# A change to a kernel

A Trainium2 kernel in Tile. Each change is traced through the code before it is run; then its result is given, and at the end why.

## The inputs

From the reference program:

~~~python
D_MODEL = 1024
BATCH = 1
SEQ = 512
DEPTH = 1
RET_HEADS = 4
RET_DV = D_MODEL // RET_HEADS
RET_DK = RET_DV // 2
RET_CHUNK = 128
SC_WIDTH = D_MODEL
CONV_WIDTH = 3
NSA_DH = 64
NSA_HEADS = D_MODEL // NSA_DH
NSA_KV_HEADS = 4
NSA_HPG = NSA_HEADS // NSA_KV_HEADS
CMP_BLOCK = 32
CMP_STRIDE = 16
CMP_HIDDEN = 256
SLC_BLOCK = 64
N_SELECT = 16
WINDOW = 512
Q_CHUNK = 64
D_FF = ((8 * D_MODEL // 3 + 127) // 128) * 128
N_BRANCH = 3
EPS = 1e-6
NEG = -1e30
FORCE = 1e6
RET_QK_W = RET_HEADS * RET_DK
RET_V_W = RET_HEADS * RET_DV
NSA_Q_W = NSA_HEADS * NSA_DH
NSA_KV_W = NSA_KV_HEADS * NSA_DH
IN_SPLITS = (RET_QK_W, RET_QK_W, RET_V_W, RET_V_W, SC_WIDTH, SC_WIDTH, SC_WIDTH,
             NSA_Q_W, 6 * NSA_KV_W, 3 * NSA_HEADS, N_BRANCH * D_MODEL)
IN_WIDTH = sum(IN_SPLITS)
IN_OFFSETS = tuple(np.cumsum(IN_SPLITS)[:-1].tolist())
DN_HEADS = 4
DN_HEAD_DIM = 128
DN_WIDTH = DN_HEADS * DN_HEAD_DIM
DN_QKV_WIDTH = 3 * DN_WIDTH
DN_CONV = 4
DN_CHUNK = 64
SWA_HEADS = 8
def setup_inputs(seed=0):
    out = dict(first_inputs(seed))
    for name, value in second_inputs(seed + 1).items():
        if name != "x":
            out[name + "_2"] = value
    return out
def setup_inputs(seed=0):
    import zlib
    import numpy as np
    out = dict(_drawn_inputs(seed))
    spreads = {}
    factors = {'ret_norm_w': 8.0,
     'nsa_cmp_pos': 8.0,
     'ffn_norm_w': 3.63,
     'attn_norm_2': 4.7,
     'dn_out_norm_2': 7.789,
     'swa_q_norm_2': 8.0,
     'swa_k_norm_2': 8.0,
     'swa_sinks_2': 64.0,
     'rel_bias_2': 21.542,
     'ffn_norm_2': 14.244}
    for name, (base, spread) in spreads.items():
        noise = np.random.default_rng([zlib.crc32(name.encode()), seed]).standard_normal(out[name].shape)
        drawn = base * np.exp(spread * noise) if base else spread * noise
        out[name] = __import__('jax').numpy.asarray(drawn.astype(out[name].dtype))
    for name, factor in factors.items():
        out[name] = (out[name] * factor).astype(out[name].dtype)
    return out
~~~

## The kernel

This version passes the check below. Parts that the changes do not touch are left out, as marked.

~~~python
import math
from contextlib import ExitStack
import numpy as np
import concourse.bass as bass
import concourse.tile as tile
from concourse import mybir
F32 = mybir.dt.float32
F32R = mybir.dt.float32r
I32 = mybir.dt.int32
AF = mybir.ActivationFunctionType
OP = mybir.AluOpType
AX = mybir.AxisListType
T = 512
NT = 4
D = 1024
KD = 8
FF = 2816
NF = FF // 128
# ... lines 19 to 28 left out
V_KG = V_QG + 1
V_PK = V_KG + 1
V_PV = V_PK + 16
V_N = V_PV + 16
R_RET = 0
R_DNO = 1024
# ... lines 35 to 37 left out
R_N = R_DT + 4
def _f(a):
    return np.ascontiguousarray(a, dtype=np.float32)
def _tiles(w):
    k, n = w.shape
    return np.ascontiguousarray(w.reshape(k // 128, 128, n // 128, 128).transpose(2, 1, 0, 3))
# ... lines 44 to 77 left out
        same = (p[:, None] // (2 * b)) == (cols[None] // (2 * b))
# ... lines 79 to 104 left out
def nsa_head(j, s):
    p, i = divmod(j, 4)
    return 8 * p + 4 * s + i
def prep(i):
    i = {k: np.asarray(v) for k, v in i.items()}
    a = {}
    a["xT"] = np.ascontiguousarray(i["x"][0].T.reshape(KD, 128, T).transpose(1, 0, 2))
# ... lines 112 to 114 left out
    for n, k in (("rq", 512), ("rk", 512), ("rv", 1024), ("rg", 1024), ("sb", 1024), ("sc", 1024), ("sx", 1024),
                 ("nq", 1024), ("kc", 256), ("vc", 256), ("ks", 256), ("vs", 256), ("kw", 256), ("vw", 256),
# ... lines 117 to 119 left out
    perm = np.concatenate([np.arange(64) + 64 * nsa_head(j, s) for j in range(8) for s in range(2)])
    a["w_kcvc"] = _tiles(np.concatenate([o["kc"], o["vc"]], 1))
    a["w_kswk"] = _tiles(np.concatenate([o["ks"], o["kw"]], 1))
    a["w_nq"] = _tiles(o["nq"][:, perm])
    a["w_rqk"] = _tiles(np.concatenate([o["rq"], o["rk"]], 1))
    a["w_sc"] = np.ascontiguousarray(np.stack([_tiles(o["sc"]), _tiles(o["sx"]), _tiles(o["sb"])], 1))
    a["w_mg"] = _tiles(o["mg"])
    a["w_vs"] = _blocks(o["vs"], [256])[0]
    a["w_vw"] = _blocks(np.concatenate([o["vw"], o["ng"]], 1), [304])[0]
    a["w_rv"] = np.stack(_blocks(o["rv"], [256] * 4))
# ... lines 130 to 136 stand in the diff
    a["w_fd"] = _tiles(i["w_ffn_down"][0])
    a["cw1"] = np.ascontiguousarray(i["nsa_cmp_w1"][0].reshape(2, 16, 128, 256).transpose(0, 2, 1, 3))
    a["cw2"] = np.ascontiguousarray(i["nsa_cmp_w2"][0].reshape(2, 2, 128, 64).transpose(2, 0, 1, 3))
    a["cw2"] = np.concatenate([a["cw2"], a["cw2"]], 3)
    w = i["w_in_2"][0]
    qkv, z, ba, sq, sk, sv, gt = np.split(w, [1536, 2048, 2056, 2568, 2696, 2824], axis=1)
    a["x_qkv"] = _tiles(qkv)
    p2 = np.concatenate([np.arange(64) + 64 * h for j in range(4) for h in (j, 4 + j)])
    a["x_sqk"] = _tiles(np.concatenate([sq[:, p2], sk], 1))
    a["x_zb"] = np.stack(_blocks(np.concatenate([sv, ba, z], 1), [324, 324]))
    a["x_gt"] = _tiles(gt)
    a["x_bd"] = _tiles(i["w_branch_dn_2"][0])
    a["x_bs"] = _tiles(i["w_branch_swa_2"][0])
    a["x_wo"] = _tiles(i["w_out_2"][0])
    a["x_gu"] = np.ascontiguousarray(np.stack([_tiles(i["w_gate_2"][0]), _tiles(i["w_up_2"][0])], 1))
    a["x_dn"] = _tiles(i["w_down_2"][0])
    pos = i["nsa_cmp_pos"][0].reshape(2, 16, 128)
# ... lines 154 to 159 left out
    v += [pos[0].T, pos[1].T]
    a["vecs"] = np.ascontiguousarray(np.concatenate(v, 1))
    a["rows"] = np.concatenate([i["ret_norm_w"][0], i["dn_out_norm_2"][0], i["swa_sinks_2"][0], i["dn_a_log_2"][0],
# ... lines 163 to 165 left out
    for k, names in enumerate(C_SETS):
# ... lines 167 to 170 left out
class Kern:
    def __init__(self, tc, A, out, ctx, dbg=None):
        self.tc, self.nc, self.A, self.out, self.dbg = tc, tc.nc, A, out, dbg or {}
        P = lambda n, b, **k: ctx.enter_context(tc.tile_pool(name=n, bufs=b, **k))
        self.cp = P("consts", 1)
        self.up = P("units", 16)
        self.wp = P("weights", 2)
        self.sp = P("work", 2)
        self.pp = P("psum", 2, space=bass.MemoryType.PSUM)
        self.dp = P("scratch", 1, space=bass.MemoryType.DRAM)
        self.last = self.first = None
    def unit(self, dt=F32, shape=(128, 4, 512)):
        return self.up.tile(list(shape), dt, name="u")
    def units(self, n, dt=F32):
        ts = [self.unit(dt) for _ in range((n + 3) // 4)]
        return lambda k, c=slice(None): ts[k // 4][:, k % 4, c]
    def ps(self, kind, bufs):
        return self.pp.tile([128, 512], F32, name=kind, bufs=bufs)
    def psg(self):
        return self.ps("g", 2)
    def pss(self):
        return self.ps("s", 2)
    def pst(self):
        return self.ps("t", 2)
    def tmp(self, n=512, tag="w"):
        return self.sp.tile([128, 512], F32, name=tag, bufs={"w": 5, "st": 3, "sm": 2, "PT": 2}[tag])[:, :n]
    def small(self, name, n, bufs=2, dt=F32):
        return self.sp.tile([128, n], dt, name=name, bufs=bufs)
    def after(self, ins, dep):
        if dep is not None:
            self.tc.add_manual_dep(ins.ins, dep.ins.name,
                                   mybir.DependencyInfo(mybir.DependencyClass.NoSync, mybir.DependencyReason.DATA),
                                   reason="keeps its place")
        return ins
    def load(self, dst, src, dep=None):
        return self.after(self.nc.gpsimd.dma_start(dst, src), dep)
# ... lines 207 to 211 left out
    def const(self, n):
        s, o, k = C_OFF[n]
        return self.consts[s][:, o:o + k]
    def load_consts(self, s):
        t = self.cp.tile([128, C_LEN[s] if s == 0 else max(C_LEN[1:])], F32, name="c0" if s == 0 else "c1")
        self.load(t[:, :C_LEN[s]], self.A[f"consts{s}"], self.last)
        self.consts[s] = t
    def mm(self, out, l, r, start, stop):
        self.last = self.nc.tensor.matmul(out, l, r, start=start, stop=stop)
        return self.last
    def split(self, hi, lo, src, scale=None):
        nc = self.nc
        if scale is None:
            nc.scalar.activation(hi, src, AF.Copy)
            nc.vector.tensor_sub(lo, src, hi.bitcast(F32))
# ... lines 227 to 233 stand in the diff
        n = int(np.prod(ap.shape[1:]))
# ... lines 235 to 247 stand in the diff
            for k in range(n):
                s = slice(k * 128, (k + 1) * 128)
                q = k0 + k
                self.mm(p, wh[:, s], xh(q), q == 0, False)
                self.mm(p, wh[:, s], xl(q), False, False)
                self.mm(p, wl[:, s], xh(q), False, q == nk - 1)
        return p
    def gemm_nat(self, w, n, xh, xl, evac):
        step = 1024 // n
        ch = []
        for k0 in range(0, KD, step):
            m = min(step, KD - k0)
            ch.append((k0, m) + self.weight(w[:, k0:k0 + m, :]))
        for t in range(NT):
            p = self.psg()
            for k0, m, wh, wl in ch:
                for k in range(m):
                    s = slice(k * n, (k + 1) * n)
                    q = k0 + k
                    ts = slice(t * 128, (t + 1) * 128)
                    self.mm(p[:, :n], xh(q, ts), wh[:, s], q == 0, False)
                    self.mm(p[:, :n], xh(q, ts), wl[:, s], False, False)
                    self.mm(p[:, :n], xl(q, ts), wh[:, s], False, q == KD - 1)
            evac(t, p)
    def rsqrt(self, v, n, name="rs"):
        nc = self.nc
        y = self.small(name + "y", n, 1, dt=I32)
        nc.vector.tensor_scalar(y, v.bitcast(I32), 1, None, op0=OP.logical_shift_right)
        nc.vector.tensor_scalar(y, y, -1.0, 1597463007.0, op0=OP.mult, op1=OP.add)
        y = y.bitcast(F32)
        a = self.small(name + "a", n, 1)
        r = self.small(name + "r", n)
# ... lines 280 to 299 left out
    def row_bcast(self, r, name="R"):
        p = self.ps("o", 1)
        for t in range(NT):
            self.nc.tensor.transpose(p[:, t * 128:(t + 1) * 128], r[:, t:t + 1].to_broadcast([128, 128]), self.ident)
        R = self.cp.tile([128, 512], F32, name=name)
        self.nc.vector.tensor_copy(R, p)
        return R
    def square_add(self, acc, k, x, scale=None):
        nc = self.nc
        sq = acc[0] if k == 0 else self.tmp(tag="sm")
        if scale is None:
            nc.scalar.activation(sq, x, AF.Square)
        else:
            nc.scalar.activation(sq, x, AF.Square, scale=scale)
        if k == KD - 1:
            acc.append(sq)
        elif k:
            nc.vector.tensor_add(acc[0], acc[0], sq)
    def accum(self, name="acc"):
        return [self.cp.tile([128, 512], F32, name=name)]
    def finish_norm(self, acc):
        nc = self.nc
        r = self.rsqrt(self.mean_eps(self.colsum(acc)), 4)
        self.set_norm(r)
    def set_norm(self, r):
        nc = self.nc
        self.r = self.cp.tile([128, 4], F32, name="rkeep")
        self.rh = self.cp.tile([128, 4], F32, name="rhkeep")
        nc.vector.tensor_copy(self.r, r)
        nc.vector.tensor_scalar(self.rh, r, 0.5, None, op0=OP.mult)
        self.R = self.row_bcast(r)
    def scaled(self, p, out=None):
        t = self.tmp() if out is None else out
        self.nc.vector.tensor_mul(t, p, self.R)
        return t
    def setup(self):
        nc, A = self.nc, self.A
        self.vecs = self.cp.tile([128, V_N], F32, name="vecs")
        nc.scalar.dma_start(self.vecs, A["vecs"])
# ... lines 339 to 345 stand in the diff
        acc = self.accum()
        for k in range(KD):
            self.split(xh(k), xl(k), x(k), self.vec(NORM1 + k))
        self.xh, self.xl = xh, xl
        self.consts = {}
        self.load_consts(0)
        self.load_consts(1)
        self.rows = self.cp.tile([128, R_N - R_DNO], F32, name="rows")
        self.load(self.rows, A["rows"][:, R_DNO:R_N].to_broadcast([128, R_N - R_DNO]))
        self.ident = self.const("ident")
        for k in range(KD):
            self.square_add(acc, k, x(k))
        self.finish_norm(acc)
        self.first = first
    def conv(self, dst, src, w, nt, stride, j):
        nc = self.nc
        nc.scalar.activation(dst, src, AF.Copy, scale=self.vec(w + (nt - 1) * stride + j))
# ... lines 363 to 376 stand in the diff
        gl = self.sp.tile([128, 2, 128], F32, name="zz", bufs=3)
        for hh in range(2):
            p = self.ps("o", 1)
            for i in range(16):
                self.mm(p[:, :128], w1[i // 8][:, i % 8, hh * 128:(hh + 1) * 128], blk[:, i, :], i == 0, i == 15)
            x = self.tmp(128)
            nc.scalar.activation(x, p[:, :128], AF.Copy)
            y = self.tmp(128)
            nc.vector.tensor_mul(y, x, x)
            nc.vector.tensor_scalar(y, y, 0.044715, 1.0, op0=OP.mult, op1=OP.add)
            nc.vector.tensor_mul(y, y, x)
            nc.scalar.activation(y, y, AF.Tanh, scale=math.sqrt(2.0 / math.pi))
            nc.vector.scalar_tensor_tensor(y, y, 1.0, x, op0=OP.add, op1=OP.mult)
            nc.vector.tensor_scalar(gl[:, hh, :], y, 0.5, None, op0=OP.mult)
# ... lines 391 to 461 stand in the diff
        q = self.tmp()
        nc.vector.scalar_tensor_tensor(q, p, 0.125, self.R, op0=OP.mult, op1=OP.mult)
        st = [self.sp.tile([128, 512], F32R, name="st", bufs=3) for s in range(2)]
        for s in range(2):
            rows, oth = slice(64 * s, 64 * s + 64), slice(64 - 64 * s, 128 - 64 * s)
# ... lines 467 to 555 stand in the diff
        for k in range(nk):
            p = self.pst()
            for t in range(NT):
                nc.tensor.transpose(p[:, t * 128:(t + 1) * 128], src(t, slice(k * 128, (k + 1) * 128)), self.ident)
            self.split(yh(k), yl(k), p)
        return yh, yl
    def ret_proj(self):
        nc, A = self.nc, self.A
        rot = self.unit(shape=(128, 2, 512))
        self.load(rot, A["rot"].rearrange("p (a c) -> p a c", a=2), self.last)
        nc.vector.tensor_mul(rot, rot, self.R[:, None, :].to_broadcast([128, 2, 512]))
        q, k = self.units(4), self.units(4)
        for j in range(8):
            p = self.gemm(A["w_rqk"][j], self.xh, self.xl)
            dst = q(j) if j < 4 else k(j - 4)
            b = self.tmp()
            nc.vector.tensor_mul(dst, p, rot[:, 0, :])
            nc.vector.tensor_mul(b[0:64], p[64:128], rot[64:128, 1, :])
            nc.vector.tensor_mul(b[64:128], p[0:64], rot[0:64, 1, :])
            nc.gpsimd.tensor_add(dst, dst, b)
        rv = [self.unit(shape=(128, 2, 1024)) for _ in range(2)]
        for h in range(RH):
            def ev(t, p):
                nc.scalar.activation(rv[t // 2][:, t % 2, h * 256:(h + 1) * 256], p[:, :256], AF.Copy, scale=self.r[:, t:t + 1])
            self.gemm_nat(A["w_rv"][h], 256, self.xh, self.xl, ev)
        self.rq, self.rk, self.rv = q, k, rv
    def ret_attn(self):
        nc, A = self.nc, self.A
        w = self.unit(shape=(128, 1024))
        self.load(w, A["rows"][:, R_RET:R_RET + 1024].to_broadcast([128, 1024]), self.last)
        nc.vector.tensor_scalar(w, w, 0.5, None, op0=OP.mult)
        self.ry = [self.unit(shape=(128, 2, 1024)) for _ in range(2)]
        for h in range(RH):
            dec = self.tmp()
            self.load(dec, A["decay"][:, h * 512:(h + 1) * 512], self.last)
            ST = self.unit()
            for k in range(NT):
                N = 512 - 128 * k
                S = self.pss()
# ... lines 595 to 597 left out
            def ev(t, p):
                y = self.ry[t // 2][:, t % 2, hc]
                nc.scalar.activation(y, p[:, :256], AF.Tanh, scale=self.rh[:, t:t + 1])
                nc.vector.scalar_tensor_tensor(y, y, 1.0, p[:, :256], op0=OP.add, op1=OP.mult)
                nc.gpsimd.tensor_mul(y, y, w[:, hc])
            self.gemm_nat(A["w_rg"][h], 256, self.xh, self.xl, ev)
            mv = self.sp.tile([128, 4, 2], F32, name="mv", bufs=2)
            for t in range(NT):
                O = self.pst()[:, :256]
# ... lines 607 to 613 left out
            v = self.small("rvv", 4)
            nc.vector.tensor_scalar(v, mv[:, :, 1], EPS, None, op0=OP.add)
            r = self.rsqrt(v, 4, "rt")
            nc.vector.tensor_mul(r, r, self.r)
            for t in range(NT):
                y = self.ry[t // 2][:, t % 2, hc]
                nc.scalar.activation(y, y, AF.Copy, scale=r[:, t:t + 1])
    def short_conv(self, n):
        nc, A = self.nc, self.A
        if n == 0:
            self.R2 = self.cp.tile([128, 512], F32, name="R2")
            nc.gpsimd.tensor_mul(self.R2, self.R, self.R)
            self.sch, self.scl = self.units(KD, F32R), self.units(KD, F32R)
        pc = self.gemm(A["w_sc"][n, 0], self.xh, self.xl)
        sc = self.tmp()
        nc.vector.tensor_mul(sc, pc, self.R2)
        px = self.gemm(A["w_sc"][n, 1], self.xh, self.xl)
        nc.vector.tensor_mul(sc, sc, px)
        c = self.tmp()
        self.conv(c, sc, V_SC, 3, 8, n)
        nc.gpsimd.tensor_mul(c, c, self.R)
        pb = self.gemm(A["w_sc"][n, 2], self.xh, self.xl)
        nc.vector.tensor_mul(c, c, pb)
        self.split(self.sch(n), self.scl(n), c)
    def gate(self, w):
        th = self.scaled(self.gemm(w, self.xh, self.xl))
        self.nc.scalar.activation(th, th, AF.Tanh, scale=0.5)
        return th
    def merge(self, gates, out_w, yh, yl, merged, first, nk=KD):
        nc = self.nc
        for n in range(KD):
            th = gates(n)
            p = self.gemm(out_w[n], yh, yl, nk)
            if first:
                nc.vector.scalar_tensor_tensor(merged(n), th, 1.0, p, op0=OP.add, op1=OP.mult)
# ... lines 649 to 659 stand in the diff
        acc = self.accum()
        acc2 = self.accum("R2") if scale is not None else None
        store = self.dp.tile([KD, 128, 512], F32, name=name)
        for n in range(KD):
            r = res(n)
            p = self.gemm(w[n], yh, yl, nk)
            nc.vector.tensor_add(r, r, p)
            self.split(xh(n), xl(n), r, norm(n))
            self.square_add(acc, n, r)
            if scale is not None:
                self.square_add(acc2, n, r, scale(n))
            nc.gpsimd.dma_start(store[n], r)
            self.dump(f"{name}_{n}", r)
        self.xh, self.xl = xh, xl
        return store, acc, acc2
    def reload(self, src):
        r = self.tmp(tag="st")
        self.load(r, src, self.last)
        return r
    def ffn1(self):
        nc, A = self.nc, self.A
        gh, gl = self.units(NF, F32R), self.units(NF, F32R)
        for n in range(NF):
            ta = self.scaled(self.gemm(A["w_fu"][n, 0], self.xh, self.xl))
            a = self.tmp()
            self.conv(a, ta, V_FC, 3, 44, n)
            th = ta
            nc.scalar.activation(th, a, AF.Tanh, scale=0.5)
            tv = self.scaled(self.gemm(A["w_fu"][n, 1], self.xh, self.xl))
            v = self.tmp()
            self.conv(v, tv, V_FC, 3, 44, NF + n)
            nc.vector.scalar_tensor_tensor(a, th, 1.0, a, op0=OP.add, op1=OP.mult)
            nc.gpsimd.tensor_mul(a, a, v)
            self.split(gh(n), gl(n), a, 0.5)
        return gh, gl
    def block1(self):
        A = self.A
        self.nsa_raw_keys()
        self.nsa_compress()
        self.nsa_keys()
# ... lines 700 to 721 stand in the diff
        fw2 = self.cp.tile([128, 8], F32, name="fw2")
        self.nc.vector.tensor_mul(fw2, self.vecs[:, NORM_FIN:NORM_FIN + 8], self.vecs[:, NORM2:NORM2 + 8])
        return self.stream(A["w_fd"], gh, gl, NF, lambda n: self.reload(x1[n]), lambda n: fw2[:, n:n + 1],
                           lambda n: self.vec(NORM_FIN + n), "x2")
    def entry2(self, acc, acc2):
        nc = self.nc
        r1 = self.rsqrt(self.mean_eps(self.colsum(acc), name="m1"), 4, "n1")
        m2 = self.small("m2", 4)
        nc.vector.tensor_mul(m2, r1, r1)
        nc.vector.scalar_tensor_tensor(m2, self.colsum(acc2)[:, :4], 1.0 / D, m2, op0=OP.mult, op1=OP.mult)
        nc.vector.tensor_scalar(m2, m2, EPS, None, op0=OP.add)
# ... lines 733 to 736 left out
    def dn_inputs(self):
        nc, A = self.nc, self.A
        kq = [self.unit(shape=(128, 2, 4, 2, 128)) for _ in range(2)]
        self.kq = [kq[h // 2][:, h % 2] for h in range(4)]
        self.kN = self.unit(shape=(128, 16, 128))
        ss = self.sp.tile([128, 32], F32, name="dnss", bufs=1)
        late = []
        def sums(kind, h, src):
            p = self.pst()
            for t in range(NT):
                nc.tensor.transpose(p[:, t * 128:(t + 1) * 128], src[:, t, :], self.ident)
            if kind == 0:
                nc.scalar.activation(self.kN[:, h * 4:h * 4 + 4, :].rearrange("p t c -> p (t c)"), p, AF.Copy)
            jk = self.small("sj", 128, 1)
            for t in range(NT):
                i = kind * 16 + t * 4 + h
                nc.scalar.activation(jk, p[:, t * 128:(t + 1) * 128], AF.Square, accum_out=ss[:, i:i + 1])
        for j in range(8):
# ... lines 755 to 758 left out
            dst = self.kq[h][:, :, kind, :]
            c4, th4 = [a.rearrange("p (t c) -> p t c", t=4) for a in (c, th)]
# ... lines 761 to 773 left out
        nc.scalar.activation(t, c, AF.Tanh, scale=0.5)
        return c, t
    def to_tokens(self, src, dst, h, scale):
# ... lines 777 to 779 left out
        for t in range(NT):
            i = t * 4 + h
            self.nc.scalar.activation(dst[:, h * 4 + t, :], p[:, t * 128:(t + 1) * 128], AF.Copy,
                                      scale=self.dg[scale][:, i:i + 1])
# ... lines 784 to 790 left out
        nc, A = self.nc, self.A
# ... lines 792 to 808 left out
    def dn_gates(self):
        nc = self.nc
        self.load_consts(2)
        S = lambda n, w=16: self.sp.tile([128, w], F32, name="dg_" + n, bufs=1)
        v3 = lambda a: a.rearrange("p (t h) -> p t h", t=4)
        row = lambda o, w: self.rows[:, None, o - R_DNO:o - R_DNO + w].to_broadcast([128, 4, w])
# ... lines 815 to 820 left out
        nc.scalar.activation(ab, ab, AF.Ln, bias=1.0)
# ... lines 822 to 830 left out
        gl = S("gl")
# ... lines 832 to 836 left out
        for h in range(4):
# ... lines 838 to 843 left out
            t4 = self.tmp().rearrange("p (t c) -> p t c", t=4)
# ... lines 845 to 848 left out
            N = self.dn_N[:, h * 4:h * 4 + 4, :]
# ... lines 850 to 867 left out
    def dn_blocks(self, dn):
        nc = self.nc
        zz = lambda: self.sp.tile([128, 16, 16], F32, name="zz", bufs=3)
        N, Y, W = zz(), zz(), zz()
# ... lines 872 to 881 left out
        X = self.unit(shape=(128, 16, 128))
        nc.sync.dma_start(X, self.rows_of(self.dn_x))
        return X
    def dn_inverse(self):
# ... lines 886 to 911 left out
        X = self.dn_blocks(dn)
# ... lines 913 to 938 left out
    def dn_scan(self):
        nc = self.nc
        d = self.dg
        S = [None] * 4
# ... lines 943 to 964 left out
                p3 = self.ps("o2", 1)
# ... lines 966 to 1001 left out
    def bias_rows(self):
        nc, A = self.nc, self.A
        misc = self.misc
# ... lines 1005 to 1009 left out
        row = misc[:8, 1536:1920]
        nc.vector.tensor_copy(row, p[:8, :384])
        self.bias = dr = self.dp.tile([8, 128, 384], F32, name="bd")
        nc.gpsimd.dma_start(dr, row[:, None, :].to_broadcast([8, 128, 384]))
    def bias_table(self):
        self.tab = self.unit(shape=(128, 8, 256))
        dr = self.bias
        src = bass.AP(tensor=dr.tensor, offset=dr.offset + 127, ap=[[383, 128], [128 * 384, 8], [1, 256]])
        self.load(self.tab, src, self.last)
    def swa_proj(self):
        nc, A = self.nc, self.A
# ... lines 1021 to 1048 left out
        for s in range(2):
            rows, oth = slice(64 * s, 64 * s + 64), slice(64 - 64 * s, 128 - 64 * s)
# ... lines 1051 to 1055 left out
    def swa_head(self, j, s):
# ... lines 1057 to 1059 left out
        rows, oth = slice(64 * s, 64 * s + 64), slice(64 - 64 * s, 128 - 64 * s)
        q = self.swq(j)
        st = self.sp.tile([128, 512], F32R, name="st", bufs=3)
# ... lines 1063 to 1066 left out
        O = self.ps("o2", 1)
        for u in range(2):
            lg = self.sp.tile([128, 512], F32, name="sm", bufs=2).rearrange("p (a c) -> p a c", a=2)
            for v in range(2):
                nb = 2 * u + v
                S = self.pss()[:, :256]
# ... lines 1073 to 1083 left out
            us = slice(2 * u, 2 * u + 2)
# ... lines 1085 to 1089 left out
            pt = self.pst()
# ... lines 1091 to 1094 left out
            PT = self.sp.tile([128, 512], F32, name="PT", bufs=2)
# ... lines 1096 to 1105 left out
        nc.scalar.activation(es, m, AF.Exp, bias=sink)
# ... lines 1107 to 1110 left out
    def gates2(self, g, ns):
        u = self.units(len(ns))
        for i, n in enumerate(ns):
            g[n] = u(i)
            self.scaled(self.gemm(self.A["x_gt"][n], self.xh, self.xl), g[n])
            self.nc.scalar.activation(g[n], g[n], AF.Tanh, scale=0.5)
    def ffn2(self):
        nc, A = self.nc, self.A
        gh, gl = self.units(NF, F32R), self.units(NF, F32R)
        for n in range(NF):
            t = self.scaled(self.gemm(A["x_gu"][n, 0], self.xh, self.xl))
            th = self.tmp()
            nc.scalar.activation(th, t, AF.Tanh, scale=0.5)
            nc.gpsimd.tensor_mul(t, t, self.R)
            nc.vector.scalar_tensor_tensor(th, th, 1.0, t, op0=OP.add, op1=OP.mult)
            pu = self.gemm(A["x_gu"][n, 1], self.xh, self.xl)
            nc.vector.tensor_mul(th, th, pu)
            self.split(gh(n), gl(n), th, 0.5)
        return gh, gl
    def block2(self, x2, acc, acc2):
        nc, A = self.nc, self.A
        self.entry2(acc, acc2)
# ... lines 1133 to 1139 left out
        gates = [None] * 16
        self.gates2(gates, range(8, 16))
        self.bias_table()
        self.swa_proj()
        for j in range(4):
            for s in range(2):
                self.swa_head(j, s)
        ydn = self.dn_out()
        self.gates2(gates, range(8))
        merged = self.units(KD)
        yh, yl = self.to_kmajor(lambda t, c: self.ysw[:, t, c], 4)
# ... lines 1151 to 1157 stand in the diff
            self.dump(f"x3_{n}", r)
            return r
        x4, acc, _ = self.stream(A["x_wo"], mh, ml, KD, res, lambda n: self.vec(NORM_F2 + n), name="x4")
        self.finish_norm(acc)
        gh, gl = self.ffn2()
        for n in range(KD):
            r = self.reload(x4[n])
            p = self.gemm(A["x_dn"][n], gh, gl, NF)
            nc.vector.tensor_add(r, r, p)
            nc.sync.dma_start(self.out[n * 128:(n + 1) * 128, :], r)
def build(tc, A, out, dbg=None, stop=None):
# ... lines 1169 to 1172 left out
def kernel(**inputs):
# ... lines 1174 to 1177 left out
    arrays, A = {}, {}
    for n, v in a.items():
        arrays[f"in_{n}"] = v
        A[n] = nc.dram_tensor(f"in_{n}", v.shape, F32, kind="ExternalInput").ap()
# ... lines 1182 to 1186 left out
~~~

## The check

Each version is built for the chip and then run in the instruction-level simulator with its race detector on. The run must end, and the outputs must be finite and agree with the reference within bounds. A version can fail by a data race, a semaphore race, a deadlock, NaN or inf, wrong values, a read of memory that it has not written, or a refusal by the build. The simulator fills memory that was never written with NaN and refuses most reads of bytes that still belong to an earlier tile. Tile gives a tile its slot at its first write; tiles of one tag take their slots in the order in which the code first writes them, while other ready work may be reordered; a deadlock over slots is found when the kernel is built.

## Change 1, to the kernel above

~~~diff
--- before.py
+++ after.py
@@ -130,7 +130,7 @@
     a["w_rg"] = np.stack(_blocks(o["rg"], [256] * 4))
     a["w_ro"] = _tiles(i["w_ret_out"][0])
     a["w_so"] = _tiles(i["w_sc_out"][0])
-    a["w_no"] = _tiles(i["w_nsa_out"][0])
+    a["w_no"] = _tiles(i["w_nsa_out"][0][perm])
     a["w_mo"] = _tiles(i["w_mix_out"][0])
     up = _tiles(i["w_ffn_up"][0])
     a["w_fu"] = np.ascontiguousarray(np.stack([up[:NF], up[NF:]], 1))
@@ -227,7 +227,7 @@
         else:
             nc.scalar.activation(hi, src, AF.Copy, scale=scale)
             nc.vector.scalar_tensor_tensor(lo, src, scale, hi.bitcast(F32), op0=OP.mult, op1=OP.subtract)
-    def weight(self, ap):
+    def weight(self, ap, parts=1):
         if self.first is not None:
             w, self.first = self.first, None
             return w
@@ -235,13 +235,16 @@
         if len(ap.shape) == 3:
             ap = ap.rearrange("p k c -> p (k c)")
         wf = self.wp.tile([128, 1024], F32, name="wf", bufs=2)
-        self.nc.sync.dma_start(wf[:, :n], ap)
         wh = self.wp.tile([128, 1024], F32R, name="wh", bufs=3)
         wl = self.wp.tile([128, 1024], F32R, name="wl", bufs=3)
-        self.split(wh[:, :n], wl[:, :n], wf[:, :n])
+        cs = [slice(i * n // parts, (i + 1) * n // parts) for i in range(parts)]
+        for c in cs:
+            self.nc.sync.dma_start(wf[:, c], ap[:, c])
+        for c in cs:
+            self.split(wh[:, c], wl[:, c], wf[:, c])
         return wh, wl
-    def gemm(self, w, xh, xl, nk=KD):
-        p = self.psg()
+    def gemm(self, w, xh, xl, nk=KD, p=None):
+        p = self.psg() if p is None else p
         for k0 in range(0, nk, 8):
             n = min(8, nk - k0)
             wh, wl = self.weight(w[:, k0:k0 + n, :])
@@ -339,7 +342,7 @@
         x = self.units(KD)
         for k in range(KD):
             (nc.scalar if k % 2 else nc.gpsimd).dma_start(x(k), A["xT"][:, k, :])
-        first = self.weight(A["w_kcvc"][0])
+        first = self.weight(A["w_kcvc"][0], 2)
         self.ones = self.cp.tile([128, 1], F32, name="ones")
         nc.vector.memset(self.ones, 1.0)
         xh, xl = self.units(KD, F32R), self.units(KD, F32R)
@@ -363,14 +366,17 @@
         for i in range(1, nt):
             nc.vector.scalar_tensor_tensor(dst[:, i:], src[:, :T - i], self.vec(w + (nt - 1 - i) * stride + j), dst[:, i:],
                                            op0=OP.mult, op1=OP.add)
-    def compress(self, which, K2, pos):
+    def compress_loads(self, which):
         nc, A = self.nc, self.A
         w1 = self.unit(shape=(128, 8, 256)), self.unit(shape=(128, 8, 256))
         for s in range(2):
             self.load(w1[s], A["cw1"][which, :, s * 8:(s + 1) * 8, :], self.last)
         blk = self.unit(shape=(128, 16, 128))
+        self.after(nc.gpsimd.memset(blk, 0.0), self.last)
+        return w1, blk
+    def compress(self, w1, blk, K2, pos):
+        nc, A = self.nc, self.A
         b4 = blk.rearrange("p i (g c) -> p i g c", g=4)
-        self.after(nc.gpsimd.memset(blk, 0.0), self.last)
         for i in range(16):
             src = K2[:, :, 2 * i:2 * i + 481:16]
             nc.vector.tensor_scalar(b4[:, i, :, :31], src, self.vec(pos + i), None, op0=OP.add)
@@ -391,71 +397,80 @@
         return gl
     def nsa_raw_keys(self):
         nc, A = self.nc, self.A
-        self.K2 = []
+        self.K2, self.cw = [], []
         for which in range(2):
             K = self.unit(shape=(128, 4, 512))
             for pair in range(2):
-                p = self.gemm(A["w_kcvc"][which * 2 + pair], self.xh, self.xl)
+                p = self.gemm(A["w_kcvc"][which * 2 + pair], self.xh, self.xl, KD, self.pss() if which else None)
                 t = self.scaled(p)
                 for s in range(2):
                     rows = slice(64 * s, 64 * s + 64)
                     g = 2 * pair + s
                     nc.scalar.activation(K[0:64, g, :], t[rows, :], AF.Copy)
-                    nc.gpsimd.tensor_copy(K[64:128, g, 0:511], t[rows, 1:512])
+                    nc.vector.tensor_copy(K[64:128, g, 0:511], t[rows, 1:512])
             nc.gpsimd.memset(K[64:128, :, 511:512], 0.0)
+            self.cw.append(self.compress_loads(which))
             self.K2.append(K)
     def nsa_compress(self):
         nc, A = self.nc, self.A
-        misc = self.unit(shape=(128, 2048))
-        cw2 = misc[:, 0:512].rearrange("p (a b c) -> p a b c", a=2, b=2)
+        misc = self.unit(F32R, (128, 2048))
+        cw2 = self.tmp(tag="st").rearrange("p (a b c) -> p a b c", a=2, b=2)
         self.load(cw2, A["cw2"], self.last)
-        gl = self.compress(0, self.K2[0], V_PK)
+        gl = self.compress(*self.cw[0], self.K2[0], V_PK)
         p = self.ps("o", 1)
         for hh in range(2):
             self.mm(p[:, :128], cw2[:, 0, hh, :], gl[:, hh, :], hh == 0, hh == 1)
-        self.kcT = misc[:, 512:640]
-        nc.scalar.activation(self.kcT, p[:, :128], AF.Copy)
-        gl = self.compress(1, self.K2[1], V_PV)
-        vcd = misc[:, 1024:2048].rearrange("p (g a c) -> p g a c", g=4, a=4)
-        for g in range(4):
+        self.kc = [misc[:, o:o + 192].rearrange("p (a c) -> p a c", a=2) for o in (1536, 1728)]
+        src = p[:, :128].rearrange("p (a s c) -> p a s c", a=2, s=2)
+        zero = self.ident[:, 0:64].rearrange("p (a c) -> p a c", a=2)
+        for kc in self.kc:
+            nc.vector.tensor_scalar(kc[:, :, 32:64], zero, 0.0, None, op0=OP.mult)
+        for s in range(2):
+            hi, lo = [kc[:, :, 64 * s:64 * s + 32] for kc in self.kc]
+            self.split(hi, lo, src[:, :, s, :])
+        gl = self.compress(*self.cw[1], self.K2[1], V_PV)
+        self.vcd = vcd = [self.small("sq2", 128)[:64] for pair in range(2)]
+        for pair in range(2):
             p = self.ps("o", 1)
-            gb = self.tmp(256).rearrange("p (a b c) -> p a b c", a=2, b=4)
-            nc.gpsimd.tensor_copy(gb, gl[:, :, None, g * 32:(g + 1) * 32].to_broadcast([128, 2, 4, 32]))
             for hh in range(2):
-                self.mm(p[:, :64], gb[:, hh].rearrange("p a c -> p (a c)"), cw2[:, 1, hh, 0:64], hh == 0, hh == 1)
-            nc.vector.tensor_mul(vcd[:, g], p[:, None, :64].to_broadcast([128, 4, 64]),
-                                 self.const("band")[:, :, None].to_broadcast([128, 4, 64]))
-        self.vcd = vcd
+                self.mm(p[:64, :64], gl[:, hh, pair * 64:(pair + 1) * 64], cw2[:, 1, hh, 0:64], hh == 0, hh == 1)
+            for s in range(2):
+                nc.vector.tensor_scalar(vcd[pair][:, s * 64:(s + 1) * 64], p[:64, :64], self.const("band")[:64, s:s + 1], None, op0=OP.mult)
+        b = [misc[:, o:o + 512] for o in (0, 512, 1024)] + [self.cp.tile([128, 512], F32R, name="acc")]
+        self.pbuf, self.pn = ((b[1], b[2]), (b[0], b[3])), 0
     def nsa_keys(self):
         nc, A = self.nc, self.A
         xh, xl = self.xh, self.xl
-        self.KH, self.KL = [], self.unit(F32R)
+        self.KH, self.KL = [self.unit(F32R, (128, 2, 2, 512)) for _ in range(2)], self.unit(F32R)
         for br in range(2):
-            KH = self.unit(F32R)
-            self.KH.append(KH)
             for pair in range(2):
+                KH = self.KH[pair][:, :, br, :]
                 p = self.gemm(A["w_kswk"][br * 2 + pair], xh, xl)
                 t = self.tmp()
                 nc.vector.scalar_tensor_tensor(t, p, -1.0, self.R, op0=OP.mult, op1=OP.mult)
                 KL = self.KL[:, br * 2 + pair, :]
                 for s in range(2):
                     rows, oth = slice(64 * s, 64 * s + 64), slice(64 - 64 * s, 128 - 64 * s)
-                    g = 2 * pair + s
-                    nc.scalar.activation(KH[rows, g, :], t[rows, :], AF.Copy)
-                    nc.scalar.activation(KH[oth, g, :], t[rows, :], AF.Copy)
-                    nc.vector.tensor_sub(KL[rows, :], t[rows, :], KH[rows, g, :].bitcast(F32))
-        self.V = self.unit(shape=(128, 4, 2, 256))
+                    nc.scalar.activation(KH[rows, s, :], t[rows, :], AF.Copy)
+                    nc.scalar.activation(KH[oth, s, :], t[rows, :], AF.Copy)
+                    nc.vector.tensor_sub(KL[rows, :], t[rows, :], KH[rows, s, :].bitcast(F32))
+        self.V = [self.unit(F32R, (128, 4, 4, 128)) for _ in range(2)]
         self.gates = self.cp.tile([128, 4, 48], F32, name="gates")
+        def ev(br, t, p):
+            src = p[:, :256].rearrange("p (g d) -> p g d", g=4)
+            hi, lo = self.V[br][:, t, :, 0:64], self.V[br][:, t, :, 64:128]
+            r = self.r[:, t:t + 1]
+            nc.scalar.activation(hi, src, AF.Copy, scale=r)
+            nc.vector.scalar_tensor_tensor(lo, src, r, hi.bitcast(F32), op0=OP.mult, op1=OP.subtract)
         def ev_s(t, p):
-            nc.scalar.activation(self.V[:, t, 0, :], p[:, :256], AF.Copy, scale=self.r[:, t:t + 1])
+            ev(0, t, p)
         def ev_w(t, p):
-            nc.scalar.activation(self.V[:, t, 1, :], p[:, :256], AF.Copy, scale=self.r[:, t:t + 1])
+            ev(1, t, p)
             nc.scalar.activation(self.gates[:, t, :], p[:, 256:304], AF.Tanh, scale=self.rh[:, t:t + 1])
         self.gemm_nat(A["w_vs"], 256, xh, xl, ev_s)
         self.gemm_nat(A["w_vw"], 304, xh, xl, ev_w)
         nc.vector.tensor_scalar(self.gates, self.gates, 0.5, 0.5, op0=OP.mult, op1=OP.add)
-        self.y = self.unit(shape=(128, 2, 1024)), self.unit(shape=(128, 2, 1024))
-        self.Sc = self.unit(shape=(128, 4, 16, 32))
+        self.y = self.units(8)
     def nsa_query(self, j):
         nc = self.nc
         p = self.gemm(self.A["w_nq"][j], self.xh, self.xl)
@@ -467,89 +482,117 @@
             nc.scalar.activation(st[s][rows], q[rows, :], AF.Copy)
             nc.vector.tensor_sub(st[s][oth], q[rows, :], st[s][rows].bitcast(F32))
         return st
-    def nsa_cmp_scores(self, j, st):
-        nc = self.nc
-        c = self.ps("o", 1)
+    def nsa_cmp(self, j, st):
+        nc = self.nc
+        pair = j // 4
+        c = self.ps("o", 1)[:64]
         for s in range(2):
-            h = nsa_head(j, s)
-            g = h // 4
-            for t in range(NT):
-                self.mm(c[:, (s * 4 + t) * 32:(s * 4 + t) * 32 + 32], st[s][:, t * 128:(t + 1) * 128].bitcast(F32),
-                        self.kcT[:, g * 32:(g + 1) * 32], True, True)
-            nc.vector.tensor_add(self.Sc[:, :, h, :], c[:, s * 128:(s + 1) * 128].rearrange("p (t c) -> p t c", t=4),
-                                 self.const("cmask").rearrange("p (t c) -> p t c", t=4))
-    def nsa_head_attn(self, j, s, st):
-        nc = self.nc
-        h = nsa_head(j, s)
-        g, pair = h // 4, h // 8
-        rows = slice(64 * s, 64 * s + 64)
-        O = self.ps("o2", 1).rearrange("p (t b d) -> p t b d", t=4, b=2)
-        den = self.small("den", 8)
-        mn = self.small("mn", 8)
-        for br in range(2):
-            for t in range(NT):
-                ix = t * 2 + br
-                L = (t + 1) * 128
-                N = max(L, 256)
-                q = slice(t * 128, (t + 1) * 128)
-                S = self.pss()
-                self.mm(S[:, :N], st[:, q], self.KH[br][:, g, :N], True, False)
-                self.mm(S[:, :N], st[rows, q], self.KL[rows, br * 2 + pair, :N], False, True)
-                sm = self.sp.tile([128, 512], F32, name="sm", bufs=2)
-                nc.vector.tensor_tensor_reduce(out=sm[:, :L], in0=S[:, :L], in1=self.const("causal")[:, 512 - L:512], scale=1.0,
-                                               scalar=3e38, op0=OP.add, op1=OP.min, accum_out=mn[:, ix:ix + 1])
-                nc.scalar.activation(sm[:, :L], sm[:, :L], AF.Exp, bias=mn[:, ix:ix + 1], scale=-1.0,
-                                     accum_out=den[:, ix:ix + 1])
-                pt = self.pst()
-                for k in range(t + 1):
-                    nc.tensor.transpose(pt[:, k * 128:(k + 1) * 128], sm[:, k * 128:(k + 1) * 128], self.ident)
-                PT = self.sp.tile([128, 512], F32, name="PT", bufs=2)
-                if (t + br) % 2:
-                    nc.vector.tensor_copy(PT[:, :L], pt[:, :L])
-                else:
-                    nc.scalar.activation(PT[:, :L], pt[:, :L], AF.Copy)
-                for k in range(t + 1):
-                    self.mm(O[:, t, br, :], PT[:, k * 128:(k + 1) * 128], self.V[:, k, br, g * 64:(g + 1) * 64], k == 0, k == t)
-        sc = self.small("scl", 8)
-        nc.vector.reciprocal(sc, den)
-        gv = self.gates.rearrange("p t (h b) -> p t h b", b=3)
-        nc.vector.tensor_mul(sc.rearrange("p (t b) -> p t b", b=2), sc.rearrange("p (t b) -> p t b", b=2), gv[:, :, h, 1:3])
-        to = self.tmp()
-        nc.vector.tensor_mul(to.rearrange("p (i d) -> p i d", d=64), O.rearrange("p t b d -> p (t b) d"),
-                             sc[:, :, None].to_broadcast([128, 8, 64]))
-        t4 = to.rearrange("p (t b d) -> p t b d", t=4, b=2)
-        for u in range(2):
-            dst = self.y[u][:, :, h * 64:(h + 1) * 64]
-            nc.gpsimd.tensor_add(dst, t4[:, 2 * u:2 * u + 2, 0, :], t4[:, 2 * u:2 * u + 2, 1, :])
-    def nsa_cmp_out(self):
-        nc = self.nc
-        Sc = self.Sc.rearrange("p t h c -> p (t h) c")
-        mx = self.small("cmx", 64, 1)
-        nc.vector.tensor_reduce(mx, Sc, axis=AX.X, op=OP.max)
-        nc.vector.tensor_sub(Sc, Sc, mx[:, :, None].to_broadcast([128, 64, 32]))
-        nc.scalar.activation(Sc, Sc, AF.Exp)
-        nc.vector.tensor_reduce(mx, Sc, axis=AX.X, op=OP.add)
+            for i, kc in enumerate(self.kc):
+                self.mm(c, kc[:, pair, 32 * s:32 * s + 64], st[s], s == i == 0, s == i == 1)
+        cs = self.tmp()[:64]
+        nc.scalar.activation(cs, c, AF.Copy)
+        c = self.ps("o", 1)[:, :256]
+        for t in range(NT):
+            nc.tensor.transpose(c[:, t * 64:(t + 1) * 64], cs[:, t * 128:(t + 1) * 128], self.ident[:64, :64])
+        c4 = c.rearrange("p (t s c) -> p t s c", t=4, s=2)
+        P = self.tmp(256)
+        P3 = P.rearrange("p (i c) -> p i c", c=32)
+        mask = self.const("cmask").rearrange("p (t c) -> p t c", t=4)
+        nc.vector.tensor_add(P.rearrange("p (t s c) -> p t s c", t=4, s=2), c4, mask[:, :, None, :].to_broadcast([128, 4, 2, 32]))
+        mx = self.small("cmx", 8)
+        m3 = mx[:, :, None].to_broadcast([128, 8, 32])
+        nc.vector.tensor_reduce(mx, P3, axis=AX.X, op=OP.max)
+        nc.gpsimd.tensor_sub(P3, P3, m3)
+        nc.scalar.activation(P, P, AF.Exp)
+        nc.vector.tensor_reduce(mx, P3, axis=AX.X, op=OP.add)
         nc.vector.reciprocal(mx, mx)
         gv = self.gates.rearrange("p t (h b) -> p t h b", b=3)
-        m4 = mx.rearrange("p (t h) -> p t h", t=4)
-        nc.vector.tensor_mul(m4, m4, gv[:, :, :, 0])
-        nc.vector.tensor_scalar(m4[:, 0, :], m4[:, 0, :], self.const("any1"), None, op0=OP.mult)
-        nc.vector.tensor_mul(Sc, Sc, mx[:, :, None].to_broadcast([128, 64, 32]))
+        h = nsa_head(j, 0)
+        nc.vector.tensor_mul(mx.rearrange("p (t s) -> p t s", s=2), mx.rearrange("p (t s) -> p t s", s=2), gv[:, :, h:h + 5:4, 0])
+        nc.vector.tensor_scalar(mx[:, 0:2], mx[:, 0:2], self.const("any1"), None, op0=OP.mult)
+        nc.gpsimd.tensor_mul(P3, P3, m3)
+        pt = self.pst()
         for t in range(NT):
-            pt = self.pst()
-            for g in range(4):
-                nc.tensor.transpose(pt[:, g * 128:(g + 1) * 128],
-                                    self.Sc[:, t, 4 * g:4 * g + 4, :].rearrange("p h c -> p (h c)"), self.ident)
-            PT = self.sp.tile([128, 512], F32, name="PT", bufs=2)
-            nc.scalar.activation(PT, pt, AF.Copy)
-            for u in range(2):
-                O = self.ps("o2", 1)
+            nc.tensor.transpose(pt[:64, t * 128:(t + 1) * 128], P[:, t * 64:(t + 1) * 64], self.ident)
+        PT = self.tmp()
+        nc.scalar.activation(PT[:64], pt[:64], AF.Copy)
+        C = self.ps("o", 1)
+        self.mm(C, self.vcd[pair], PT[:64], True, True)
+        nc.scalar.activation(self.y(j), C, AF.Copy)
+    def nsa_head_attn(self, j, s, st):
+        nc = self.nc
+        h = nsa_head(j, s)
+        pair, g = j // 4, 2 * (j // 4) + s
+        rows, oth = slice(64 * s, 64 * s + 64), slice(64 - 64 * s, 128 - 64 * s)
+        KH, KL = self.KH[pair], self.KL
+        O = self.ps("o2", 1)
+        den, mn, sc = self.small("den", 8), self.small("mn", 8), self.small("scl", 8)
+        gv = self.gates.rearrange("p t (h b) -> p t h b", b=3)
+        causal = self.const("causal")
+        def softmax(out, S, ix):
+            L = S.shape[1]
+            nc.vector.tensor_tensor_reduce(out=out, in0=S, in1=causal[:, 512 - L:512], scale=1.0, scalar=3e38, op0=OP.add,
+                                           op1=OP.min, accum_out=mn[:, ix:ix + 1])
+            nc.scalar.activation(out, out, AF.Exp, bias=mn[:, ix:ix + 1], scale=-1.0, accum_out=den[:, ix:ix + 1])
+        def scores(t, br):
+            q, N = slice(t * 128, (t + 1) * 128), (t + 1) * 128
+            S = self.pss()[:, :N]
+            self.mm(S, st[:, q], KH[:, s, br, :N], True, False)
+            self.mm(S, st[rows, q], KL[rows, br * 2 + pair, :N], False, True)
+            return S
+        S0 = self.pss()[:, :256].rearrange("p (b k) -> p b k", b=2)
+        self.mm(S0, st[:, 0:128], KH[:, s, :, 0:128], True, False)
+        self.mm(S0, st[rows, 0:128], KL[rows, pair:4:2, 0:128], False, True)
+        early = [self.tmp(tag=n) for n in ("sm", "PT")]
+        for br in range(2):
+            softmax(early[br][:, 0:128], S0[:, br, :], br * 2)
+        for u in range(2):
+            for br in range(2):
+                if u == 0:
+                    parts = [early[br][:, 0:128], early[br][:, 128:384]]
+                    softmax(parts[1], scores(1, br), br * 2 + 1)
+                else:
+                    parts = []
+                    for t in (2, 3):
+                        parts.append(self.tmp((t + 1) * 128, ("sm", "PT")[t - 2]))
+                        softmax(parts[-1], scores(t, br), 4 + br * 2 + t - 2)
+                us = slice(4 * u + 2 * br, 4 * u + 2 * br + 2)
+                nc.vector.reciprocal(sc[:, us], den[:, us])
+                nc.vector.tensor_mul(sc[:, us], sc[:, us], gv[:, 2 * u:2 * u + 2, h, 1 + br])
                 for v in range(2):
-                    g = 2 * u + v
-                    self.mm(O[:, v * 256:(v + 1) * 256], PT[:, g * 128:(g + 1) * 128],
-                            self.vcd[:, g].rearrange("p a d -> p (a d)"), True, True)
-                dst = self.y[t // 2][:, t % 2, u * 512:(u + 1) * 512]
-                nc.vector.tensor_add(dst, dst, O)
+                    ix = us.start + v
+                    if v:
+                        nc.scalar.activation(parts[v], parts[v], AF.Copy, scale=sc[:, ix:ix + 1])
+                    else:
+                        nc.vector.tensor_scalar(parts[v], parts[v], sc[:, ix:ix + 1], None, op0=OP.mult)
+                for kp in range(u + 1):
+                    diag = kp == u
+                    pt = self.pst()
+                    for kk in range(2):
+                        k = 2 * kp + kk
+                        for v in range(2):
+                            if k <= 2 * u + v:
+                                c = (1 - kk) * 256 + v * 128
+                                nc.tensor.transpose(pt[:, c:c + 128], parts[v][:, k * 128:(k + 1) * 128], self.ident)
+                    self.pn += 1
+                    ph, pl = self.pbuf[self.pn % 2]
+                    c0 = 128 if diag else 0
+                    if diag:
+                        nc.gpsimd.memset(ph[:, 0:128].bitcast(F32), 0.0)
+                        nc.gpsimd.memset(pl[:, 0:128].bitcast(F32), 0.0)
+                    self.split(ph[:, c0:], pl[:, c0:], pt[:, c0:])
+                    for kk in range(2):
+                        k = 2 * kp + kk
+                        cs = slice((1 - kk) * 256, (2 - kk) * 256)
+                        o = O[:, u * 256:(u + 1) * 256]
+                        w = self.V[br][:, k, g, :]
+                        self.mm(o, w, ph[:, cs], br == 0 and k == 0, False)
+                        self.mm(o, w, pl[:, cs], False, br == 1 and k == 2 * u + 1)
+        y = self.y(j)
+        lo = self.tmp()
+        nc.scalar.activation(lo[rows], O[oth], AF.Copy)
+        nc.vector.tensor_add(y[rows], y[rows], O[rows])
+        nc.gpsimd.tensor_add(y[rows], y[rows], lo[rows])
     def to_kmajor(self, src, nk):
         nc = self.nc
         yh, yl = self.units(nk, F32R), self.units(nk, F32R)
@@ -649,11 +692,11 @@
             else:
                 nc.vector.scalar_tensor_tensor(th, th, 1.0, p, op0=OP.add, op1=OP.mult)
                 nc.gpsimd.tensor_add(merged(n), merged(n), th)
-    def halve_split(self, merged):
-        mh, ml = self.units(KD, F32R), self.units(KD, F32R)
+    def split_all(self, src, scale=None):
+        hi, lo = self.units(KD, F32R), self.units(KD, F32R)
         for n in range(KD):
-            self.split(mh(n), ml(n), merged(n), 0.5)
-        return mh, ml
+            self.split(hi(n), lo(n), src(n), scale)
+        return hi, lo
     def stream(self, w, yh, yl, nk, res, norm, scale=None, name="x1"):
         nc = self.nc
         xh, xl = self.units(KD, F32R), self.units(KD, F32R)
@@ -700,22 +743,21 @@
         st = self.nsa_query(0)
         for j in range(8):
             nxt = self.nsa_query(j + 1) if j < 7 else None
-            self.nsa_cmp_scores(j, st)
+            self.nsa_cmp(j, st)
             for s in range(2):
                 self.nsa_head_attn(j, s, st[s])
             self.short_conv(j)
             st = nxt
-        self.nsa_cmp_out()
         merged = self.units(KD)
         gate = lambda o: (lambda n: self.gate(A["w_mg"][o + n]))
         self.merge(gate(8), A["w_so"], self.sch, self.scl, merged, True)
         self.ret_proj()
         self.ret_attn()
-        yh, yl = self.to_kmajor(lambda t, c: self.y[t // 2][:, t % 2, c], KD)
+        yh, yl = self.split_all(self.y)
         self.merge(gate(16), A["w_no"], yh, yl, merged, False)
         yh, yl = self.to_kmajor(lambda t, c: self.ry[t // 2][:, t % 2, c], KD)
         self.merge(gate(0), A["w_ro"], yh, yl, merged, False)
-        mh, ml = self.halve_split(merged)
+        mh, ml = self.split_all(merged, 0.5)
         x1, acc, _ = self.stream(A["w_mo"], mh, ml, KD, lambda n: self.reload(A["xT"][:, n, :]), lambda n: self.vec(NORM_F1 + n))
         self.finish_norm(acc)
         gh, gl = self.ffn1()
@@ -1151,7 +1193,7 @@
         self.merge(lambda n: gates[8 + n], A["x_bs"], yh, yl, merged, True, 4)
         yh, yl = self.to_kmajor(lambda t, c: ydn[:, t, c], 4)
         self.merge(lambda n: gates[n], A["x_bd"], yh, yl, merged, False, 4)
-        mh, ml = self.halve_split(merged)
+        mh, ml = self.split_all(merged, 0.5)
         def res(n):
             r = self.reload(x2[n])
             nc.vector.scalar_tensor_tensor(r, r, self.vec(NORM_FIN + n), self.R1, op0=OP.mult, op1=OP.mult)
~~~

### Trace

1. Hunks in order.
- `prep`: rows of `w_nsa_out` reordered by `perm`.
- `weight`: a `parts` argument splits the DMA and the hi/lo split by columns.
- `gemm`: takes an optional PSUM tile; `setup` passes `parts` 2.
- `compress`: its loads and memset become `compress_loads`.
- `nsa_raw_keys`: `which` 1 uses tag "s"; one copy moves from gpsimd to vector.
- `nsa_compress`: F32R `misc` with `kc` hi/lo; `cw2` in tag "st"; `vcd` in tag "sq2"; `pbuf` from `misc` and tag "acc".
- `nsa_keys`: new layouts of `KH` and `V`; `y` becomes two units, feature-major.
- `nsa_cmp`: replaces the score and output functions, using "o", "t", "w" and "cmx".
- `nsa_head_attn`: rewritten with transposed output in "o2".
- `split_all` replaces `halve_split`; block1 and block2 calls follow.

2. `weight` with `parts` 2: n = 1024, so the slices are 0:512 and 512:1024 of `wf`, `wh` and `wl`. All 1024 columns are written before `gemm` reads `wh[:, s]` for k = 0..7. With `parts` 1 the slice is 0:n, so w_vw pieces of 3 × 304 = 912 behave as before.

3. Is the `w_no` row order that of `y`? `perm` lists, for j and then s, the 64 columns of `nsa_head(j, s)`. `y(j)` rows 64s..64s+63 hold head (j, s). The k-tile index n of `split_all` is j, so the orders agree.

4. Unit slots (16). xh and xl hold 4. Each `which` takes K, two w1 and blk, so 8 in all; with `misc` the count is 13, or 15 if x still holds 2. `KH`, `KL`, `V` and `y` need 2+1+2+2 = 7. After compression frees the 8, the loop holds 4 + 1 + 5 + 2 + 4 (`sch`, `scl`) = 16, exactly the bound. Can a waiting first write close a cycle? `V` waits only for `compress`, whose operands were written earlier: `self.cw.append(self.compress_loads(which))`. `merged` comes after the loop, when `misc`, `KH`, `KL` and `V` are finished. There is no cycle.

5. Other tags. "st" has 3 slots: `cw2` ends with the `vcd` matmuls. In the loop two are current and one belongs to `nxt`; its second tile waits for `st[0]`, whose last reader is head s = 0. That head needs "s", "t", "o2", "sm" and "PT". The query's `q` occupies one of 5 "w" slots while `cs`, `P`, `PT` and `lo` can use four, so progress continues. "acc": the setup accumulator ends in `finish_norm`, and the next `accum()` is in `stream`, after the last use of `pbuf`. "sq2" has two slots for two `vcd` tiles; the printed loop code requests no further "sq2". Its other users, if any, are left out.

6. `kc`: 192 columns make a = 2, c = 96. Zeros go to 32:64, s = 0 to 0:32 and s = 1 to 64:96. For s = 0 the slice 0:64 is [k0, 0]; for s = 1 the slice 32:96 is [0, k1]. The matmul order (0,0), (0,1), (1,0), (1,1) starts only at `s == i == 0` and stops only at (1,1). Output row 32s + c therefore receives its own group's score. `kc` rows repeat in both 64-row halves because `cw2` was doubled in `prep`, so hi and lo of q in `st[s]` are both contracted.

7. The rest of `nsa_cmp`. `cs` [64,512] is transposed by a 64×64 identity into columns t·64 + 32s + c, which is `(t s c)`. `h:h+5:4` selects h and h+4, the two values of `nsa_head`; for j = 7 they are 11 and 15 of 16. P is transposed to `pt[:64]`. `vcd[pair]` has rows 32s + c and columns 64s + d, masked by `band` column s. Row 64s + d of C thus comes only from its own head. Three uses of the single "o" bank each evacuate before the next first write. GPSIMD touches only P and mx, which are in SBUF.

8. Head attention for t = 0. `S0` is [128, 2, 128]; `KH[:, s, :, 0:128]` covers both branches and `KL[rows, pair:4:2, 0:128]` gives indices pair and pair+2, matching the write index `br * 2 + pair`. Softmax columns are 0, 2 (t = 0), 1, 3 (t = 1), then 4..7; `us` = 4u + 2br covers each pair once both are written.

9. Transposes. u = 0: k = 0 fills 256 and 384, k = 1 only 128 (v = 1). Columns 0:128 of `pt` are unwritten, but `self.split(ph[:, c0:], pl[:, c0:], pt[:, c0:])` begins at 128 and the two memsets fill 0:128 of `ph` and `pl`. u = 1, kp = 0 fills all four; kp = 1 again leaves 0:128. `cs` gives k even 256:512 and k odd 0:256, agreeing with `c`. No NaN is read.

10. Does the second start in the O bank damage the first? Each half of O is one group across both branches: start at br 0, k 0; stop at br 1, k = 2u + 1. The Trainium skill's PSUM page says `first_mm` clears bits over the whole bank but keeps data. Half u = 0 has closed in code order before half u = 1 starts. An early u = 1 matmul would harm it, since its split needs no memset and could be ready sooner. Both matmuls write the same tile and bank, which Tile keeps in queue order; the matmuls themselves complete in program order by the same page.

11. `pbuf`: columns 0:512, 512:1024 and 1024:1536 of `misc` plus the "acc" tile, with `kc` at 1536:1920; disjoint. Six increments per head alternate the pairs; the tile regions carry the write-after-read edges.

12. Final sum. `V` columns 0:64 are hi and 64:128 lo, so O rows 0:64 and 64:128 are the two partial products. `y[rows]` takes `O[rows]` and, by `lo[rows]`, `O[oth]`; for both s the sum is complete. The vector add has one PSUM input; gpsimd reads only `lo` and `y`.

13. Operand types. `kc`/`st`, `V`/`ph` and `KH`/`st` are F32R pairs; `vcd`/`PT` and `gl`/`cw2` are F32 pairs. The open point is `memset(ph[:, 0:128].bitcast(F32), 0.0)`, F32 zeros later read as F32R; zero is unchanged in value. Whether the builder demands an F32R producer, the Trainium skill does not say.

14. Forecast: a pass. The riskiest new access is the untransposed 0:128 of `pt` and `ph`, closed by `c0 = 128 if diag else 0` with the memsets. The remaining risk is a build refusal over the F32 zeros, or an unseen use of a tag.

Verdict before the run: it passes the check (chance of passing: 76 in 100).

### Result

The version passed the check.

## Why change 1 passed

A near version failed with a data race:

~~~text
PsumBankConflict: PSUM bank conflict (core 0): PE WRITE(o_994) and the earlier PE WRITE(o_994) both use PSUM bank 0, partitions 0-31, and nothing orders them: the earlier instruction is PE instruction #516 and engine PE is only synchronized with PE instructions through #490. PSUM collision: two Tensor Engine matmuls from different row tiles (stationary operands at SBUF partitions 0 and 64, tiling mode 64x128) write the same PSUM bank quadrant (partitions 0-63 and 0-63) without ordering. The PE array runs different row tiles of one tiling mode concurrently; on trn2 this is NRT error 1004 (PSUM_COLLISION) at 4 or more fp32 columns per matmul and silently wrong sums at 1-2 columns.
[cut]
~~~

From that version to this one:

~~~diff
--- before.py
+++ after.py
@@ -421,14 +421,12 @@
         for hh in range(2):
             self.mm(p[:, :128], cw2[:, 0, hh, :], gl[:, hh, :], hh == 0, hh == 1)
-        self.kch = misc[:, 1536:1728].rearrange("p (a c) -> p a c", a=2)
-        self.kcl = self.small("sr", 128, dt=F32R).rearrange("p (a c) -> p a c", a=2)
-        nc.vector.tensor_scalar(self.kch[:, :, 32:64], self.ident[:, 0:64].rearrange("p (a c) -> p a c", a=2), 0.0, None, op0=OP.mult)
-        nc.vector.tensor_scalar(self.kcl, self.ident.rearrange("p (a c) -> p a c", a=2), 0.0, None, op0=OP.mult)
+        self.kc = [misc[:, o:o + 192].rearrange("p (a c) -> p a c", a=2) for o in (1536, 1728)]
         src = p[:, :128].rearrange("p (a s c) -> p a s c", a=2, s=2)
+        zero = self.ident[:, 0:64].rearrange("p (a c) -> p a c", a=2)
+        for kc in self.kc:
+            nc.vector.tensor_scalar(kc[:, :, 32:64], zero, 0.0, None, op0=OP.mult)
         for s in range(2):
-            rows, oth = slice(64 * s, 64 * s + 64), slice(64 - 64 * s, 128 - 64 * s)
-            hi = self.kch[:, :, 64 * s:64 * s + 32]
-            nc.scalar.activation(hi, src[:, :, s, :], AF.Copy)
-            nc.vector.tensor_sub(self.kcl[rows, :, 32 * s:32 * s + 32], src[rows, :, s, :], hi[rows].bitcast(F32))
+            hi, lo = [kc[:, :, 64 * s:64 * s + 32] for kc in self.kc]
+            self.split(hi, lo, src[:, :, s, :])
         gl = self.compress(*self.cw[1], self.K2[1], V_PV)
         self.vcd = vcd = [self.small("sq2", 128)[:64] for pair in range(2)]
@@ -490,7 +488,6 @@
         c = self.ps("o", 1)[:64]
         for s in range(2):
-            rows = slice(64 * s, 64 * s + 64)
-            self.mm(c, self.kch[:, pair, 32 * s:32 * s + 64], st[s], s == 0, False)
-            self.mm(c, self.kcl[rows, pair, :], st[s][rows], False, s == 1)
+            for i, kc in enumerate(self.kc):
+                self.mm(c, kc[:, pair, 32 * s:32 * s + 64], st[s], s == i == 0, s == i == 1)
         cs = self.tmp()[:64]
         nc.scalar.activation(cs, c, AF.Copy)
~~~

The near version broke in the compressed-score group in `nsa_cmp`, where four matmuls accumulate into one `c` of tag "o". The rule comes from the message and from the Trainium skill's PSUM page: matmuls from different row tiles of one tiling mode may not write one PSUM bank quadrant unordered.

The near version issued `self.mm(c, self.kcl[rows, pair, :], st[s][rows], False, s == 1)`. Its stationary operand starts at partition 0 for s = 0 and at 64 for s = 1, and both write the 64 partitions of `c`. The message reports exactly this: operands "at SBUF partitions 0 and 64", partitions 0-63 twice, tile `o_994`. Among the printed lines only the two `kcl` matmuls fit this. The full-height `kch` matmul issued between them did not order them for the race detector.

The passing version uses `self.mm(c, kc[:, pair, 32 * s:32 * s + 64], st[s], s == i == 0, s == i == 1)`. All four contract 128 partitions, so no second row tile exists.

Half-height matmuls remain in `nsa_head_attn`, on `st[rows, q]`. There s is fixed for the call, so each `S` or `S0` receives half-height matmuls from one row tile only, and `softmax` reads it before its slot is reused.

On a chip. No chip run of this version is shown, and a pass in the simulator leaves that open.

The trace in hindsight. The forecast was right. Step 6 comes nearest the deciding fact: it lists four matmuls whose `kc` rows fill both 64-row halves. It treats that as arithmetic and never asks about row tiles. Step 10 relies on "complete in program order", which suffices for its full-height O matmuls, but it omits the row-tile exception that broke the near version; step 8 does not test the `rows` matmuls for it either. So the pass rests partly on an unexamined risk. 

The result settles step 13's doubt: the build accepts the F32 zeros read as F32R. It also settles, for build and simulator, the slot count of step 4 and the slot doubt of step 5, which rested partly on left-out lines ("sq2" users).

To carry over. When matmuls with operands sliced at partitions 0 and 64 accumulate into one PSUM tile, check whether two row tiles of one tiling mode write the same bank quadrant; TensorE queue order does not cover that case.
